# A change to a kernel

A Trainium2 kernel in Tile. Each change is traced through the code before it is run; then its result is given, and at the end why.

## The inputs

From the reference program:

~~~python
D_MODEL = 1024
BATCH = 1
SEQ = 512
DEPTH = 2
N_EVEN = (DEPTH + 1) // 2
N_ODD = DEPTH // 2
HEAD_DIM = 64
ATT_HEADS = D_MODEL // (2 * HEAD_DIM)
ATT_WIDTH = ATT_HEADS * HEAD_DIM
ROPE_DIM = HEAD_DIM // 4
ROPE_THETA = 500000.0
DILATED_BRANCHES = ((128, 1), (512, 4), (2048, 16))
ATT_BLOCK = 128
NEG_INF = -1e30
SSM_WIDTH = D_MODEL - ATT_WIDTH
SSM_GROUP = 16
SSM_GROUPS = SSM_WIDTH // SSM_GROUP
SSM_STATE = 64
EVEN_IN = 3 * ATT_WIDTH + SSM_WIDTH
LRU_WIDTH = D_MODEL
LRU_BLOCKS = 4
LRU_BLOCK_DIM = LRU_WIDTH // LRU_BLOCKS
CONV_WIDTH = 4
RG_C = 8.0
FFN_HIDDEN = -(-8 * D_MODEL // (3 * 256)) * 256
NORM_EPS = 1e-6
kernel_name = 'hybrid_dilated_attn_s5_rglru_block'
~~~

The reference program's inputs, by name, type and shape:

~~~text
x: float32 [1, 512, 1024]
positions: int32 [1, 512]
norm_mix_pre: float32 [2, 1024]
norm_mix_post: float32 [2, 1024]
norm_ffn_pre: float32 [2, 1024]
norm_ffn_post: float32 [2, 1024]
ev_w_in: float32 [1, 1024, 2048]
ev_w_out: float32 [1, 1024, 1024]
s5_a_re: float32 [1, 32, 64]
s5_a_im: float32 [1, 32, 64]
s5_log_dt: float32 [1, 32]
s5_b_re: float32 [1, 32, 64, 16]
s5_b_im: float32 [1, 32, 64, 16]
s5_c_re: float32 [1, 32, 16, 64]
s5_c_im: float32 [1, 32, 16, 64]
s5_d: float32 [1, 32, 16]
s5_w_glu: float32 [1, 512, 512]
od_w_in: float32 [1, 1024, 2048]
od_w_out: float32 [1, 1024, 1024]
rg_conv_w: float32 [1, 4, 1024]
rg_conv_b: float32 [1, 1024]
rg_w_r: float32 [1, 4, 256, 256]
rg_b_r: float32 [1, 1024]
rg_w_i: float32 [1, 4, 256, 256]
rg_b_i: float32 [1, 1024]
rg_lam: float32 [1, 1024]
ffn_w_gate: float32 [2, 1024, 2816]
ffn_w_up: float32 [2, 1024, 2816]
ffn_w_down: float32 [2, 2816, 1024]
~~~

## The kernel

This version passes the check below. Parts that the changes do not touch are left out, as marked.

~~~python
import heapq
import math
from contextlib import ExitStack
import numpy as np
import concourse.bass as bass
import concourse.tile as tile
from concourse import mybir
from concourse._compat import with_exitstack
F32 = mybir.dt.float32
F32R = mybir.dt.float32r
I32 = mybir.dt.int32
AF = mybir.ActivationFunctionType
ALU = mybir.AluOpType
PSUM = bass.MemoryType.PSUM
DRAM = bass.MemoryType.DRAM
P = 128
S = 512
D = 1024
NF = D // P
NT = S // P
HID = 2816
NH = HID // P
HEADS = 8
HD = 64
RH = 8
EPS = 1e-6
SG = 32
SP = 64
CH = 16
TC = 8
NK = S // TC
MAGIC = 12582912.0
S5_FIRST = 18000.0
S5_STEP = 7800.0
EV_TAIL = 4
EXTRA = 10
NORM_CS = (1400.0, 3000.0)
NORM_BC = (1500.0, 3000.0)
NORM_F = 1000.0
NDVE = 1
AT_D = 2
GLU_G = 10
GLU_P = 13
TURN = 9000.0
# ... lines 45 to 48 left out
GELU_A = 0.7978845608028654
GELU_B = 0.044715
def _split_const(v, bits):
    m, e = math.frexp(v)
    return math.ldexp(math.floor(math.ldexp(m, bits)), e - bits)
TWO_PI = 2.0 * math.pi
# ... lines 55 to 57 left out
PI_F = float(np.nextafter(np.float32(math.pi), np.float32(0)))
C_ID = 0
C_PERM = C_ID + P
C_BIAS = C_PERM + P
C_JR = C_BIAS + 512
C_FREQ = C_JR + 9
C_EYE16 = C_FREQ + RH
C_N = C_EYE16 + CH
# ... lines 66 to 89 left out
):
    nc = tc.nc
    dve, act, pool = nc.vector, nc.scalar, nc.gpsimd
    sb = ctx.enter_context(tc.tile_pool(name="sb", bufs=1))
    psum = ctx.enter_context(tc.tile_pool(name="psum", bufs=1, space=PSUM))
    dr = ctx.enter_context(tc.tile_pool(name="dr", bufs=1, space=DRAM))
    def dump(name, ap):
        if dbg is not None and name in dbg:
            nc.sync.dma_start(dbg[name], ap)
    sets = {}
    def share(**kw):
        for k, v in kw.items():
            sets[k] = list(v)
    def bank(name, use="main"):
        q = sets[use]
        q.append(q.pop(0))
        return psum.tile([P, 512], F32, tag=f"bank{q[-1]}", name=name)
    def side(name):
        return bank(name, "side")
# ... lines 109 to 112 left out
    def start(gen, delay=0.0):
        heapq.heappush(steps, (clock[0] + delay, seq[0], gen))
        seq[0] += 1
    def step_one():
        due, _, gen = heapq.heappop(steps)
        clock[0] = max(clock[0], due)
        try:
            start(gen, next(gen))
        except StopIteration:
            pass
    def tick():
        while steps and steps[0][0] <= clock[0]:
            step_one()
    def drain():
        while steps:
            step_one()
    in_order = [False]
    pe_order = [False]
    ready = set()
    def seq_of(ins):
        if in_order[0]:
            tc.keep_in_program_order(ins)
    class Products:
        def matmul(self, o, lhsT, rhs, start, stop):
            self.pin(nc.tensor.matmul(o, lhsT=lhsT, rhs=rhs, start=start, stop=stop))
            n = 1
            for s in rhs.shape[1:]:
                n *= s
            clock[0] += max(n, 128) * 4 / 2.4 if rhs.dtype == F32 else n / 2.4
        def pin(self, ins):
            if in_order[0] or pe_order[0]:
                tc.keep_in_program_order(ins)
        def transpose(self, o, i, ident):
            self.pin(nc.tensor.transpose(o, i, ident))
            clock[0] += P * 2 / 2.4
    pe = Products()
    HT = S // 2
    HS = [slice(0, HT), slice(HT, S)]
    places = [(sb, f"w{i}") for i in range(22)]
    retired = set()
    def place(nm, dtype, base=None):
        p = next(p for p in places if base is None or p[0] is base)
        places.remove(p)
        return p[0].tile([P, S], dtype, tag=p[1], name=nm), p
    def give(ps):
        places.extend(p for p in ps if p not in retired)
    def shaped(t, n):
        return t.rearrange("p (k n) -> p k n", n=n)
    class Raw:
        def __init__(self, nk, n, nm, src=None, base=None):
            self.n, self.step = n, S // n
            self.parts, self.places = [], []
            for i in range(0, nk, self.step):
                t, p = place(f"wraw_{nm}_{i}", F32, base)
                self.parts.append(shaped(t, n))
                self.places.append(p)
                if src is not None:
                    nc.sync.dma_start(self.parts[-1], src[:, i:i + self.step])
        def free(self):
            give(self.places)
    class Chunk:
# ... lines 174 to 196 left out
        def __call__(self, k):
            hi, lo = self.parts[k // self.step]
            return hi[:, k % self.step], lo[:, k % self.step]
        def free(self):
            give(self.places)
    def wchunk(src, nk, n, nm, **kw):
        return Chunk(Raw(nk, n, nm, src), nm, **kw)
    def wcols(w, c0, nk, nm, **kw):
        return wchunk(w[:, c0:c0 + P].rearrange("(k p) n -> p k n", p=P), nk, P, nm, **kw)
    def wrows(w, k0, nk, c0, nm, **kw):
        return wchunk(w[k0 * P:(k0 + nk) * P, c0:c0 + 512].rearrange("(k p) n -> p k n", p=P), nk, 512, nm, **kw)
    def wrows_cg(w, k0, nk, c0, nm, **kw):
        raw = Raw(nk, 512, nm)
        for k in range(nk):
            nc.sync.dma_start(raw.parts[k][:, 0], w[(k0 + k) * P:(k0 + k + 1) * P, c0:c0 + 512].rearrange(
                "(g c) n -> c g n", c=CH))
        return Chunk(raw, nm, **kw)
    def mm3(o, a, bhi, blo, first, last):
        ahi, alo = a
        pe.matmul(o, lhsT=ahi, rhs=bhi, start=first, stop=False)
        pe.matmul(o, lhsT=ahi, rhs=blo, start=False, stop=False)
        pe.matmul(o, lhsT=alo, rhs=bhi, start=False, stop=last)
        tick()
    cst = sb.tile([P, C_N], F32, name="cst")
    nc.sync.dma_start(cst[:, 0:P], consts[:, 0:P])
    tab_cm = tc.tile_pool(name="s5tab", bufs=1)
    tabp = tab_cm.__enter__()
    first_cm = tc.tile_pool(name="first", bufs=1)
    fp = first_cm.__enter__()
    xtok = [fp.tile([P, D], F32, name=f"xtok{t}") for t in range(NT)]
    vecs = [fp.tile([SP, P], F32, name=f"vec{i}") for i in range(2)]
    def load_x(t):
        nc.sync.dma_start(xtok[t], x[0, t * P:(t + 1) * P, :])
    vcol = {}
    def load_vecs(i, lst):
        row = 0
        for nm, ap in lst:
            f = ap.flatten_outer_dims() if len(ap.shape) > 2 else ap
            n = int(np.prod(ap.shape)) // P
            nc.sync.dma_start(vecs[i][row:row + n, :], f.rearrange("a (b c) -> (a b) c", c=P))
            vcol[nm] = i * SP + row
            row += n
        assert row == SP
    def s5_loads():
        rows = fp.tile([SG, 4, SP], F32, name="s5rows")
# ... lines 242 to 244 left out
        drow = fp.tile([SG, CH], F32, name="s5drow")
        nc.sync.dma_start(drow, s5_d[0])
        dt = fp.tile([P, SG], F32, name="s5dt0")
        nc.sync.dma_start(dt, s5_log_dt.partition_broadcast(P))
        cc = [fp.tile([P, 4, 2, SP], F32, name=f"s5cc{i}") for i in range(2)]
# ... lines 250 to 263 left out
    posi = sb.tile([NT, P], I32, name="posi")
# ... lines 265 to 267 left out
    ones = sb.tile([P, P], F32, name="ones")
    dve.memset(ones, 1.0)
    neghalf = sb.tile([P, NT], F32, name="neghalf")
    dve.memset(neghalf, -0.5)
    halfpi = sb.tile([P, 1], F32, name="halfpi")
    dve.memset(halfpi, math.pi / 2)
    sgn = sb.tile([P, 1], F32, name="sgn")
    dve.memset(sgn[0:SP], 1.0)
    dve.memset(sgn[SP:P], -1.0)
    cols = sb.tile([P, P], F32, name="cols")
    def turn_vecs(i):
        b = side(f"vps{i}")
        pe.transpose(b[:, 0:SP], vecs[i], ident[0:SP, 0:SP])
        dve.tensor_copy(cols[:, i * SP:(i + 1) * SP], b[:, 0:SP])
    def col(nm, i):
        r = vcol[nm] + i
        return cols[:, r:r + 1]
    turn_vecs(0)
    def rstd_of(ssum, n, nm, mark=lambda ins: None):
        t = sb.tile([P, n], F32, tag="rs_t", bufs=2, name=f"rst_{nm}")
        y = sb.tile([P, n], F32, tag="rs_y", bufs=2, name=f"rsy_{nm}")
        mark(dve.tensor_scalar(t, ssum, 1.0 / D, EPS, op0=ALU.mult, op1=ALU.add))
        mark(pool.tensor_tensor(y, t, neghalf[:, 0:n], op=ALU.pow))
        return y
    def col_sums(srcs, t0, n, nm, use="side"):
        b = bank(f"cs_{nm}", use)
        for t in range(n):
            ss = srcs(t0 + t)
            for i, s in enumerate(ss):
                pe.matmul(b[:, t:t + 1], lhsT=s, rhs=ones[:, 0:1], start=(i == 0), stop=(i == len(ss) - 1))
        return b[:, 0:n]
    def bcast_row(r, n, nm, use="side"):
        b = bank(f"bc_{nm}", use)
        for t in range(n):
            pe.matmul(b[:, t * P:(t + 1) * P], lhsT=r[:, t:t + 1].to_broadcast([P, P]), rhs=ident, start=True, stop=True)
        return b[:, 0:n * P]
    def bcast_sb(r, nm, use="side"):
        b = bcast_row(r, NT, nm, use)
        o = sb.tile([P, S], F32, tag="bcast", bufs=1, name=f"bcs_{nm}")
        act.activation(o, b, AF.Copy)
        return o
    xT = [sb.tile([P, S], F32, tag="xT", bufs=NF, name=f"xT_{f}") for f in range(NF)]
    def xg_tiles(nm):
        return ([sb.tile([P, S], F32R, tag="xh", bufs=NF, name=f"xh_{nm}{f}") for f in range(NF)],
                [sb.tile([P, S], F32R, tag="xl", bufs=NF, name=f"xl_{nm}{f}") for f in range(NF)])
    def pre_rstd(nm):
        accs = []
        for f in (0, 4, 1, 5, 2, 6, 3, 7):
            eng = dve if f < NF // 2 else pool
            if f % (NF // 2) == 0:
                accs.append(sb.tile([P, S], F32, tag="sqacc", bufs=2, name=f"sqacc_{nm}{f}"))
                act.activation(accs[-1], xT[f], AF.Square)
            else:
                q = sb.tile([P, S], F32, tag="sq", bufs=2, name=f"sq_{nm}{f}")
# ... lines 322 to 325 left out
    def out_proj(wget, ks, yh, yl, pname, layer, nm, otile, gname, glayer, ntail, tail_alloc, early):
        n = len(ks)
        o = []
        acc = sb.tile([P, S], F32, tag="sqacc", bufs=2, name=f"oacc_{nm}")
# ... lines 330 to 338 left out
        for i in range(4):
# ... lines 340 to 343 left out
            else:
                q = sb.tile([P, S], F32, tag="sq", bufs=2, name=f"osq_{nm}{i}")
# ... lines 346 to 367 left out
            def srcs(t):
                return [acc[:, t * P:(t + 1) * P], acc2[h][:, t % 2 * P:(t % 2 + 1) * P]]
# ... lines 370 to 375 left out
            def split_lo():
                f = late.pop(0)
                seq_of(dve.scalar_tensor_tensor(xl[f][:, HS[h]], xT[f][:, HS[h]], col(gname, glayer * NF + f),
                                                xh[f][:, HS[h]].bitcast(F32), op0=ALU.mult, op1=ALU.subtract))
# ... lines 380 to 396 left out
        for h in range(2):
            for i in range(4):
# ... lines 399 to 404 left out
                q = sb.tile([P, HT], F32, tag="sqh", bufs=2, name=f"oqs_{nm}{h}{i}")
# ... lines 406 to 417 left out
    def rows_of(w):
        return lambda k, c0, nm, **kw: wrows(w, k, 2, c0, nm, **kw)
    def x_split(src, h, l, g):
        act.activation(h, src, AF.Copy, scale=g)
        dve.scalar_tensor_tensor(l, src, g, h.bitcast(F32), op0=ALU.mult, op1=ALU.subtract)
    NFIRST = 4
    def first_cols(lst, nm):
        return [wcols(w, c0, NF, f"{nm}{i}", base=sb) for i, (w, c0) in enumerate(lst[:NFIRST])]
# ... lines 426 to 454 left out
    def run(gen, mid):
        next(gen)
        mid()
        for _ in gen:
            pass
    def ffn_cols(layer):
        return [(w[layer], n * P) for n in range(NH) for w in (ffn_w_gate, ffn_w_up)]
    def ffn_up(layer, xh, xl, first, nm, hp):
# ... lines 463 to 465 left out
        HK = NF // 2
        def mid():
            env["rb"] = bcast_sb(pre_rstd(nm), nm, "mid")
        def gated(gt, ut, n):
            dve.tensor_tensor(gt, gt, env["rb"], op=ALU.mult)
            act.activation(gt, gt, AF.Silu)
            pool.tensor_tensor(ut, ut, env["rb"], op=ALU.mult)
            h = hp.tile([P, S], F32, tag=f"hh{n}", name=f"hh_{nm}{n}")
            pool.tensor_tensor(h, ut, gt, op=ALU.mult)
            hidden.append(h)
        def out_tiles(n):
            return (sb.tile([P, S], F32, tag="gt", bufs=2, name=f"gt_{nm}{n}"),
                    sb.tile([P, S], F32, tag="ut", bufs=2, name=f"ut_{nm}{n}"))
        def evac(i, b):
            n = i // 2
            if i % 2 == 0:
                env[n] = out_tiles(n)
                dve.tensor_copy(env[n][0], b)
            else:
                act.activation(env[n][1], b, AF.Copy)
        heads = gemm_cols(cols2[:NFIRST], first, xh, xl, nm, evac)
        next(heads)
        def pair_weights(n, alloc=None, base=None):
            r0, r1 = [Raw(NF, P, f"{nm}{n}{i}", cols2[2 * n + i][0][:, n * P:(n + 1) * P].rearrange(
                "(k p) n -> p k n", p=P), base=base) for i in range(2)]
            (a11, a12), (a21, a22) = r0.parts, r1.parts
            rs = Raw(NF, P, f"s_{nm}{n}", base=base)
            rt = Raw(HK, P, f"t_{nm}{n}")
            (s1, s4), (s2,) = rs.parts, rt.parts
            pool.tensor_tensor(s1, a21, a22, op=ALU.add)
            pool.tensor_tensor(s2, s1, a11, op=ALU.subtract)
            pool.tensor_tensor(a21, a11, a21, op=ALU.subtract)
            pool.tensor_tensor(s4, a12, s2, op=ALU.subtract)
            return [Chunk(t, f"{nm}{n}{q}", alloc=alloc) for t, q in ((r0, "a"), (rs, "c"), (r1, "d"), (rt, "b"))]
# ... lines 500 to 502 left out
        wa, wc, wd, wb = pair_weights(
            NFIRST // 2, lambda name: hp.tile([P, S], F32R, tag=f"hh{next(own)}", name=name), sb)
        t1 = [(xh[k][:, HS[1]], xl[k][:, HS[1]]) for k in range(HK)]
        th, tl = [], []
        for k in range(HK):
            a = hp.tile([P, S], F32, tag=f"hh{7 + k % 2}", name=f"xa_{nm}{k}")
            b = hp.tile([P, S], F32, tag=f"hh{9 + k % 2}", name=f"xb_{nm}{k}")
# ... lines 510 to 517 left out
            h = hp.tile([P, 3, HT], F32R, tag="tq", bufs=8, name=f"th_{nm}{k}")
            l = hp.tile([P, 3, HT], F32R, tag="tq", bufs=8, name=f"tl_{nm}{k}")
# ... lines 520 to 528 left out
        X = {
# ... lines 530 to 536 left out
        def product(o, w2, k0, x):
            for k in range(HK):
                mm3(o, w2(k0 + k), x[k][0], x[k][1], k == 0, k == HK - 1)
        for n in range(NFIRST // 2, NH):
# ... lines 541 to 561 left out
            e = sb.tile([P, S], F32, tag="sq", bufs=2, name=f"pu_{nm}{n}")
            e2 = sb.tile([P, S], F32, tag="sqacc", bufs=2, name=f"pv_{nm}{n}")
# ... lines 564 to 574 left out
        for n in range(NH):
            if n < 4:
                h, _ = place(f"hi_{nm}{n}", F32R, hp)
            elif n < 16:
                h = sb.tile([P, S], F32R, tag="xh" if n < 12 else "xl", bufs=NF, name=f"hi_{nm}{n}")
            else:
                h = hp.tile([P, 3, HT], F32R, tag="tq", bufs=8, name=f"hi_{nm}{n}")
# ... lines 582 to 585 left out
            else:
                l = hp.tile([P, S], F32R, tag=f"hh{n - 1}", name=f"lo_{nm}{n}")
# ... lines 588 to 591 left out
    def spare(i, name):
        return sb.tile([P, S], F32, tag="gt" if i < 2 else "ut", bufs=2, name=name)
    def ffn(layer, xh, xl, first):
        with tc.tile_pool(name=f"hid{layer}", bufs=1) as hp:
# ... lines 596 to 598 left out
            def otile(i, name):
                if i < 4:
                    return spare(i, name)
                return hp.tile([P, S], F32, tag=f"hh{i - 1}", name=name)
            free = iter([21, 0, 1, 2, *range(7, 15)])
            def alloc(name):
                return hp.tile([P, S], F32R, tag=f"hh{next(free)}", name=name)
# ... lines 606 to 609 left out
    def ffn_last(xh, xl, first):
        hp = ctx.enter_context(tc.tile_pool(name="hid1", bufs=1))
# ... lines 612 to 627 left out
        def mm(t, h, k, w2):
            hi, lo = w2(h)
            tt = slice(t * P, t * P + P)
            o = banks[t][h]
            pe.matmul(o, lhsT=hh[k][:, tt], rhs=hi, start=(k == 0), stop=False)
            pe.matmul(o, lhsT=hh[k][:, tt], rhs=lo, start=False, stop=False)
            pe.matmul(o, lhsT=hl[k][:, tt], rhs=hi, start=False, stop=(k == NH - 1))
        def wdown(k):
            return wchunk(ffn_w_down[1][k * P:(k + 1) * P, :].rearrange("p (h n) -> p h n", n=S), 2, S, f"fo{k}")
# ... lines 637 to 644 left out
        for t in range(NT):
            ss = sb.tile([P, 2], F32, tag="ss", bufs=2, name=f"ss{t}")
            ys = []
            for h in range(2):
                for j in range(ntail):
                    mm(t, h, NH - ntail + j, tw[j])
                q = sb.tile([P, S], F32, tag="sq", bufs=2, name=f"fsq{t}{h}")
                act.activation(q, banks[t][h], AF.Square, accum_out=ss[:, h:h + 1])
                y = sb.tile([P, S], F32, tag="gt" if h else "ut", bufs=2, name=f"yo{t}{h}")
                dve.tensor_tensor(y, banks[t][h], grow[h], op=ALU.mult)
                ys.append(y)
            s1 = sb.tile([P, 1], F32, tag="s1", bufs=2, name=f"s1{t}")
# ... lines 657 to 661 left out
    def wrap(pl, a, n, nm, eng=None):
        eng = eng or dve
        k = pl.tile([P, n], F32, tag=f"wr{n}{'' if eng is dve else 'p'}", bufs=1, name=f"wr_{nm}")
# ... lines 665 to 669 left out
        else:
            t = pl.tile([P, n], F32, tag=f"wt{n}", bufs=1, name=f"wt_{nm}")
# ... lines 672 to 675 left out
    def sincos(pl, a, n, nm, sscale=1.0):
        s = pl.tile([P, n], F32, name=f"sin_{nm}")
        c = pl.tile([P, n], F32, name=f"cos_{nm}")
        act.activation(s, a, AF.Sin, scale=sscale)
        dve.scalar_tensor_tensor(a, a, -1.0, a, op0=ALU.mult, op1=ALU.max)
        act.activation(c, a, AF.Sin, scale=-1.0, bias=halfpi)
        return s, c
    def exp_exact(pl, a, n, nm):
        t = pl.tile([P, n], F32, name=f"ex_t_{nm}")
        k = pl.tile([P, n], F32, name=f"ex_k_{nm}")
        e = pl.tile([P, n], F32, name=f"ex_e_{nm}")
# ... lines 687 to 698 left out
    GP = 4
    def s5_turn(lp):
# ... lines 701 to 704 left out
        d2 = fp.tile([SG, CH, 2], F32, name="s5drow2")
# ... lines 706 to 709 left out
        d = lp.tile([P, SG // GP], F32, name="s5d")
        dve.tensor_copy(d, b[:, 64:72])
        ar = fp.tile([P, SG], F32, name="s5ar")
        dve.tensor_copy(ar, b[:, 0:SG])
        ai = fp.tile([P, SG], F32, name="s5ai")
        dve.tensor_copy(ai, b[:, SG:2 * SG])
        s5_raw.update(ar=ar, ai=ai)
        T = {"d": d}
        bt = [lp.tile([P, SG, CH], F32, tag=f"s5b{i}", name=f"s5b{i}") for i in range(2)]
# ... lines 719 to 722 left out
        cT = [lp.tile([P, SG, CH], F32, name=f"s5cT{i}") for i in range(2)]
# ... lines 724 to 730 left out
    def s5_params(lp, T):
        with tc.tile_pool(name="s5t", bufs=1) as tp:
            ar, ai, dt = s5_raw["ar"], s5_raw["ai"], s5_raw["dt"]
            edt, _, _ = exp_exact(tp, dt, SG, "dt")
            lam = tp.tile([P, SG], F32, name="s5lam")
            dve.tensor_tensor(lam, ar, edt, op=ALU.mult)
            th = tp.tile([P, SG], F32, name="s5th")
# ... lines 738 to 740 left out
            def outer(o, c, r, n, eng=None):
                (eng or dve).tensor_tensor(o.rearrange("p (g j) -> p g j", j=n), c.unsqueeze(2).to_broadcast([P, SG, n]),
                                  r.unsqueeze(1).to_broadcast([P, SG, n]), op=ALU.mult)
            la = tp.tile([P, SG * 9], F32, name="s5la")
            outer(la, lam, jr, 9)
            mag, mp, ms = exp_exact(tp, la, SG * 9, "mag")
            ph = tp.tile([P, SG * 9], F32, name="s5ph")
            outer(ph, th, jr, 9)
            wrap(tp, ph, SG * 9, "ph")
            ph8 = tp.tile([P, SG], F32, name="s5ph8")
            pool.tensor_scalar(ph8, th, 8.0, None, op0=ALU.mult)
            wrap(tp, ph8, SG, "ph8", pool)
            for nm, src in (("b", ph8), ("a", None)):
                pk = tp.tile([P, SG * 9], F32, name=f"s5pk{nm}")
# ... lines 755 to 758 left out
                ph64 = tp.tile([P, SG], F32, tag="s5ph64", name=f"s5ph64{nm}")
# ... lines 760 to 764 left out
            sh = tp.tile([P, SG], F32, name="s5sh")
# ... lines 766 to 768 left out
            r8 = lp.tile([P, SG], F32, name="s5r8")
            dve.tensor_copy(r8, m3[:, :, 8])
            T["r8"] = r8
            em = tp.tile([P, SG], F32, name="s5em")
            s1 = ms.rearrange("p (g j) -> p g j", j=9)[:, :, 1]
            p1 = mp.rearrange("p (g j) -> p g j", j=9)[:, :, 1]
            nr = tp.tile([P, SG], F32, name="s5nr")
# ... lines 776 to 784 left out
            den = tp.tile([P, SG], F32, name="s5den")
            den2 = tp.tile([P, SG], F32, name="s5den2")
# ... lines 787 to 790 left out
            qr = tp.tile([P, SG], F32, name="s5qr")
            qi = tp.tile([P, SG], F32, name="s5qi")
            qt = tp.tile([P, SG], F32, name="s5qt")
# ... lines 794 to 802 left out
            a1 = lp.tile([P, SG, 9], F32, name="s5a1")
            a2 = lp.tile([P, SG, 9], F32, name="s5a2")
            act.activation(a1[H0], c3[H0], AF.Copy)
            act.activation(a1[H1], s3[H1], AF.Copy, scale=-1.0)
            act.activation(a2[H0], s3[H0], AF.Copy, scale=-1.0)
            act.activation(a2[H1], c3[H1], AF.Copy, scale=-1.0)
            mr = tp.tile([P, SG, TC], F32, name="s5mr")
            mi = tp.tile([P, SG, TC], F32, name="s5mi")
            mt = tp.tile([P, SG, TC], F32, name="s5mt")
            qrb = qr.unsqueeze(2).to_broadcast([P, SG, TC])
            qib = qi.unsqueeze(2).to_broadcast([P, SG, TC])
            cr, sr = c3[:, :, 0:TC], s3[:, :, 0:TC]
            dve.tensor_tensor(mr, cr, qrb, op=ALU.mult)
            dve.tensor_tensor(mt, sr, qib, op=ALU.mult)
            dve.tensor_tensor(mr, mr, mt, op=ALU.subtract)
            dve.tensor_tensor(mi, cr, qib, op=ALU.mult)
            dve.tensor_tensor(mt, sr, qrb, op=ALU.mult)
            dve.tensor_tensor(mi, mi, mt, op=ALU.add)
            m1 = lp.tile([P, SG, TC], F32, name="s5m1")
            m2 = lp.tile([P, SG, TC], F32, name="s5m2")
            act.activation(m1[H0], mr[H0], AF.Copy)
            act.activation(m1[H1], mi[H1], AF.Copy)
            act.activation(m2[H0], mi[H0], AF.Copy, scale=-1.0)
            act.activation(m2[H1], mr[H1], AF.Copy)
            T.update(a1=a1, a2=a2, m1=m1, m2=m2)
        return T
    W4 = GP * NK
    def s5_tables(lp, T, pc):
        gs = slice(pc * GP, pc * GP + GP)
        gm = lp.tile([P, GP, 9, CH], F32, tag="s5gm", bufs=3, name=f"s5gm{pc}")
        tm = lp.tile([P, GP, 9, CH], F32, tag="s5tm", name=f"s5tm{pc}")
        def cb(i):
            return T["c"][i][:, gs].unsqueeze(2).to_broadcast([P, GP, 9, CH])
        def ab(n):
            return T[n][:, gs].unsqueeze(3).to_broadcast([P, GP, 9, CH])
        em = lp.tile([P, GP, CH, TC], F32, tag="s5em", bufs=3, name=f"s5em{pc}")
        tn = lp.tile([P, GP, CH, TC], F32, tag="s5tn", name=f"s5tn{pc}")
        def bb(i):
            return T["b"][i][:, gs].unsqueeze(3).to_broadcast([P, GP, CH, TC])
        def mb(n):
            return T[n][:, gs].unsqueeze(2).to_broadcast([P, GP, CH, TC])
        pool.tensor_tensor(em, bb(0), mb("m1"), op=ALU.mult)
        pool.tensor_tensor(tn, bb(1), mb("m2"), op=ALU.mult)
        pool.tensor_tensor(gm, cb(0), ab("a1"), op=ALU.mult)
        pool.tensor_tensor(tm, cb(1), ab("a2"), op=ALU.mult)
        dve.tensor_tensor(em, em, tn, op=ALU.add)
        dve.tensor_tensor(gm, gm, tm, op=ALU.add)
        cs = lp.tile([P, GP, 8, 8], F32, tag="s5cs", bufs=2, name=f"s5cs{pc}")
        sn = lp.tile([P, GP, 8, 8], F32, tag="s5sn", bufs=2, name=f"s5sn{pc}")
        t2 = lp.tile([P, GP, 8, 8], F32, tag="s5x2", bufs=2, name=f"s5t2{pc}")
        def ka(n):
            return T[n][:, gs, 0:8].unsqueeze(3).to_broadcast([P, GP, 8, 8])
        def kb(n):
            return T[n][:, gs, 0:8].unsqueeze(2).to_broadcast([P, GP, 8, 8])
        dve.tensor_tensor(cs, ka("ca"), kb("cb"), op=ALU.mult)
        dve.tensor_tensor(t2, ka("sa"), kb("sb"), op=ALU.mult)
        dve.tensor_tensor(cs, cs, t2, op=ALU.subtract)
        t3 = lp.tile([P, GP, 8, 8], F32, tag="s5x3", name=f"s5t3{pc}")
        pool.tensor_tensor(sn, ka("sa"), kb("cb"), op=ALU.mult)
        pool.tensor_tensor(t3, ka("ca"), kb("sb"), op=ALU.mult)
        pool.tensor_tensor(sn, sn, t3, op=ALU.add)
        return em, gm, cs.rearrange("p g a b -> p (g a b)"), sn.rearrange("p g a b -> p (g a b)")
    def swapped(lp, src, nm):
        o = lp.tile([P, W4], F32, tag="s5sw", bufs=2, name=f"s5x{nm}")
        for h in range(2):
            nc.scalar.dma_start(o[h * SP:(h + 1) * SP], src[(1 - h) * SP:(2 - h) * SP])
        return o
    def s5_piece(lp, T, pc, ud, st):
        q, g0 = pc // 2, pc % 2 * GP
        if g0 == 0:
            u = lp.tile([P, 8, NK], F32, tag="s5u", bufs=3, name=f"s5u{q}")
            nc.sync.dma_start(u, ud.rearrange("(g c) (i k) -> (c i) g k", c=CH, i=TC))
            st["u", q] = u
            st["ys", q] = lp.tile([P, 8, NK], F32, tag="s5ys", bufs=2, name=f"s5ys{q}")
        u, ys = st["u", q], st["ys", q]
        em, gm, cs, sn = s5_tables(lp, T, pc)
        yield S5_E
        bw = lp.tile([P, GP, P], F32, tag="s5bw", bufs=1, name=f"s5bw{pc}")
# ... lines 881 to 888 left out
        ws = lp.tile([P, W4], F32, tag="s5x1", bufs=2, name=f"s5ws{pc}")
        act.activation(ws, b[:, 0:W4], AF.Copy)
        wx = swapped(lp, ws, f"w{pc}")
        t = lp.tile([P, W4], F32, tag="s5x2", bufs=2, name=f"s5t{pc}")
# ... lines 893 to 895 left out
        gs = lp.tile([P, W4], F32, tag="s5x1", bufs=2, name=f"s5g{pc}")
# ... lines 897 to 901 left out
        zs = lp.tile([P, 15, CH], F32, tag="s5zs", name=f"s5zs{pc}")
        pool.memset(zs[:, 0:7], 0.0)
        b = bank(f"s5zps{pc}", "s5z")
        for g in range(GP):
            pe.matmul(b[32 * g:32 * g + 32, 0:P], lhsT=em[:, g].rearrange("p c i -> p (c i)")[:, 0:P:4],
                      rhs=gm[:, g, 0:TC, :].rearrange("p j c -> p (j c)"), start=True, stop=True)
        act.activation(zs[:, 7:].rearrange("p j c -> p (j c)"), b[:, 0:P], AF.Copy)
        dve.scalar_tensor_tensor(zs[:, 7], cst[:, C_EYE16:C_EYE16 + CH], T["d"][:, pc:pc + 1], zs[:, 7],
                                 op0=ALU.mult, op1=ALU.add)
        st["zps"] += 1
        tt = lp.tile([P, GP, P], F32, tag="s5tt", bufs=2, name=f"s5tt{pc}")
        for g in range(GP):
            z1 = zs[32 * g:32 * g + 32:2].rearrange("e l c -> e (l c)")[:, 0:P]
            nc.sync.dma_start(tt[:, g, :], bass.AP(z1.tensor, z1.offset, [list(z1.ap)[0], [CH, TC], [1, P]]))
        gx = swapped(lp, gs, f"g{pc}")
        t = lp.tile([P, W4], F32, tag="s5x2", bufs=2, name=f"s5t2{pc}")
        dve.tensor_tensor(t, sn, gx, op=ALU.mult)
        dve.tensor_tensor(gs, cs, gs, op=ALU.mult)
        xs = lp.tile([P, GP, NK], F32, tag="s5xs", bufs=2, name=f"s5xs{pc}")
        dve.memset(xs[:, :, 0:1], 0.0)
        g3 = gs.rearrange("p (g k) -> p g k", g=GP)
        t3 = t.rearrange("p (g k) -> p g k", g=GP)
        dve.tensor_tensor(xs[:, :, 1:NK], g3[:, :, 0:NK - 1], t3[:, :, 0:NK - 1], op=ALU.subtract)
        yield S5_Y
        yb = bank(f"s5y{pc}", "s5y")
# ... lines 927 to 932 left out
        if g0:
            yd = dr.tile([P, S], F32, name=f"yd{q}")
            nc.sync.dma_start(yd, ys.rearrange("p g k -> p (g k)"))
            y = sb.tile([P, S], F32, tag="sq" if q < 2 else "sqacc", bufs=2, name=f"s5yf{q}")
            nc.sync.dma_start(y.rearrange("p (j k) -> p j k", j=TC),
                              yd.rearrange("(j c) (g k) -> (c g) j k", c=CH, g=8))
            st["yf", q] = y
    def even_layer():
        w = ev_w_in[0]
        xh, xl = xg_tiles("m0")
        ub = [bank(f"ub{i}") for i in range(4)]
        for h in range(2):
# ... lines 945 to 961 left out
            if h == 0:
                T = s5_turn(tabp)
                turn_vecs(1)
        ssum = sb.tile([P, NT], F32, name="ssum0")
        sx = sb.tile([P, NT], F32, name="sx0")
        for t in range(NT):
            for h, s in enumerate((ssum, sx)):
                j = sb.tile([P, S], F32, tag="sq", bufs=2, name=f"xsq{t}{h}")
                act.activation(j, xtok[t][:, h * 512:(h + 1) * 512], AF.Square, accum_out=s[:, t:t + 1])
        dve.tensor_tensor(ssum, ssum, sx, op=ALU.add)
        r1 = rstd_of(ssum, NT, "m0")
        rq = sb.tile([P, NT], F32, name="rq")
        dve.tensor_scalar(rq, r1, -0.125, None, op0=ALU.mult)
        r = sb.tile([P, NT], F32, name="r0")
# ... lines 976 to 978 left out
        for q in range(4):
            up = sb.tile([P, TC, NK], F32, tag="gt" if q < 2 else "ut", bufs=2, name=f"up{q}")
            dve.tensor_tensor(up.rearrange("p i k -> p k i")[:, :, ::-1], ub[q].rearrange("p (k i) -> p k i", i=TC),
                              rb.rearrange("p (k i) -> p k i", i=TC), op=ALU.mult)
            ud = dr.tile([P, S], F32, name=f"ud{q}")
            nc.sync.dma_start(ud, up.rearrange("p i k -> p (i k)"))
# ... lines 985 to 988 left out
        with tc.tile_pool(name="even", bufs=1) as lp:
# ... lines 990 to 992 left out
    def even_body(w, xh, xl, r, rq, uds, T, lp):
        share(qkv=(4, 0, 1, 2, 3), s5z=(5,), s5w=(6,), s5y=(7,), turn=(2,))
        posf = sb.tile([P, HT], F32, tag="sqh", bufs=2, name="posf")[0:NT, 0:P]
# ... lines 996 to 998 left out
        posc = lp.tile([P, NT], F32, name="posc")
        dve.tensor_copy(posc, b[:, 0:NT])
        ang = lp.tile([P, NT * RH], F32, name="ang")
# ... lines 1002 to 1004 left out
        rsn, rcs = sincos(lp, ang, NT * RH, "rope")
        st = {"zps": 0}
        for pc in range(8):
            start(s5_piece(lp, T, pc, uds[pc // 2], st), S5_FIRST + S5_STEP * pc)
        def qkv_gemm(s, at_k=lambda k: None):
            banks = [bank(f"qkv{s}{t}", "qkv") for t in range(NT)]
# ... lines 1011 to 1024 left out
            for t in range(NT):
                of = lp.tile([P, S], F32, tag="av", bufs=4, name=f"v{t}") if s == 2 else spare(t, f"qk{s}{t}")
                o = of.rearrange("p (h d) -> p h d", d=HD)
                act.activation(of, banks[t], AF.Copy, scale=(rq if s == 0 else r)[:, t:t + 1])
                ts.append(o)
                if s < 2:
# ... lines 1031 to 1033 left out
                    tm = [lp.tile([P, HEADS, RH], F32, tag=f"rp{i}", bufs=1, name=f"rp{i}_{s}{t}") for i in range(4)]
# ... lines 1035 to 1037 left out
                    dve.tensor_tensor(tm[3], t1, sbb, op=ALU.mult)
                    dve.tensor_tensor(t1, tm[0], tm[1], op=ALU.subtract)
                    dve.tensor_tensor(t2, tm[2], tm[3], op=ALU.add)
            return ts
        def turned(ts, s, out):
            yield TURN
            for hp in range(4):
                b = bank(f"tr{s}{hp}", "turn")
                for t in range(NT):
                    pe.transpose(b[:, t * P:(t + 1) * P],
                                 ts[t][:, 2 * hp:2 * hp + 2, :].rearrange("p h d -> p (h d)"), ident)
                o = lp.tile([P, S], F32, tag="qkT", bufs=8, name=f"qkT{s}{hp}")
                act.activation(o, b, AF.Copy)
                out.append(o)
                yield 700.0
        yh, yl = [], []
        late = {}
        def attention(qb, hp, ls, obs):
            nk = (qb + 1) * P
            svs = []
            for e in range(2):
                hs = slice(e * HD, e * HD + HD)
                sp = bank(f"asc{qb}{hp}{e}", "score")
                pe.matmul(sp[:, 0:nk], lhsT=qT[hp][hs, qb * P:(qb + 1) * P], rhs=kT[hp][hs, 0:nk],
                          start=True, stop=True)
                sv = sb.tile([P, S], F32, tag="xh", bufs=NF, name=f"asv{qb}{hp}{e}")
                mn = lp.tile([P, 1], F32, tag="amn", bufs=4, name=f"amn{qb}{hp}{e}")
                dve.tensor_tensor_reduce(sv[:, 0:nk], sp[:, 0:nk], cst[:, C_BIAS + 512 - nk:C_BIAS + 512], 1.0, 3e38,
                                         ALU.add, ALU.min, accum_out=mn)
                with tc.issue_after(late["gelu"]) if "gelu" in late else ExitStack():
                    late["exp"] = act.activation(sv[:, 0:nk], sv[:, 0:nk], AF.Exp, scale=-1.0, bias=mn,
                                                 accum_out=ls[:, 2 * hp + e:2 * hp + e + 1]).ins
                svs.append(sv)
            yield 1
            pts = []
            for e in range(2):
                pb = bank(f"apt{qb}{hp}{e}", "turn")
                for kb in range(qb + 1):
                    pe.transpose(pb[:, kb * P:(kb + 1) * P], svs[e][:, kb * P:(kb + 1) * P], ident)
                pt = sb.tile([P, S], F32, tag="xl", bufs=NF, name=f"apT{qb}{hp}{e}")
                if e:
                    act.activation(pt[:, 0:nk], pb[:, 0:nk], AF.Copy)
                else:
                    dve.tensor_copy(pt[:, 0:nk], pb[:, 0:nk])
                pts.append(pt)
            yield 2
            ob = obs[qb]
            for kb in range(qb + 1):
                for e in range(2):
                    pe.matmul(ob[e * HD:e * HD + HD, hp * P:(hp + 1) * P], lhsT=vt[kb][:, 2 * hp + e, :],
                              rhs=pts[e][:, kb * P:(kb + 1) * P], start=(kb == 0), stop=(kb == qb))
            if hp < 3:
                return
            rl = lp.tile([P, HEADS], F32, tag="arl", bufs=2, name=f"arl{qb}")
            dve.reciprocal(rl, ls)
            rb = bank(f"arb{qb}", "turn")
            for f in range(4):
                for e in range(2):
                    pe.matmul(rb[e * HD:e * HD + HD, f * P:(f + 1) * P],
                              lhsT=rl[:, 2 * f + e:2 * f + e + 1].to_broadcast([P, HD]), rhs=ident, start=True, stop=True)
            rs = sb.tile([P, S], F32, tag="xh", bufs=NF, name=f"ars{qb}")
            act.activation(rs, rb, AF.Copy)
            of = sb.tile([P, S], F32, tag="xh", bufs=NF, name=f"aot{qb}")
            dve.tensor_tensor(of, ob, rs, op=ALU.mult)
            qs = slice(qb * P, (qb + 1) * P)
            for f in range(4):
                o = of[:, f * P:(f + 1) * P]
                act.activation(yh[f][:, qs], o, AF.Copy)
                dve.tensor_tensor(yl[f][:, qs], o, yh[f][:, qs].bitcast(F32), op=ALU.subtract)
        qT, kT = [], []
        start(turned(qkv_gemm(0), 0, qT))
# ... lines 1109 to 1116 left out
        def scores(i):
            qb, hp = units[i]
            if qb not in lss:
                lss[qb] = lp.tile([P, HEADS], F32, tag="als", bufs=2, name=f"als{qb}")
            live[i] = attention(qb, hp, lss[qb], obs)
            next(live[i])
        def at_k(k):
            if k >= NF - AT_D:
                if k == NF - AT_D:
                    while len(kT) < 4 or st["zps"] < 8:
                        step_one()
                    share(score=(1, 5))
                scores(k - NF + AT_D)
        vt = qkv_gemm(2, at_k)
        share(turn=(0, 4), att=(2,), glu=(3, 6, 7, 0))
        for f in range(4):
            yh.append(sb.tile([P, S], F32R, tag="xl", bufs=NF, name=f"yh{f}"))
            yl.append(sb.tile([P, S], F32R, tag="gt" if f < 2 else "ut", bufs=2, name=f"yl{f}"))
        gb, yf = [], []
        def glu():
            gw = [wrows_cg(s5_w_glu[0], k0, 2, 0, f"glu{k0}", view=lambda a: a.rearrange("p (q c g) -> p q g c", g=8, c=CH))
                  for k0 in (0, 2)]
            gh, gl, ps = [], [], []
            with tc.issue_after(late["exp"]):
                for q in range(4):
                    yf.append(st["yf", q])
                    late["gelu"] = act.activation(yf[q], yf[q], AF.Gelu_apprx_tanh).ins
            for q in range(4):
                h, p = place(f"glh{q}", F32R)
                l, p2 = place(f"gll{q}", F32R)
                ps += [p, p2]
                act.activation(h, yf[q], AF.Copy)
                dve.tensor_tensor(l, yf[q], h.bitcast(F32), op=ALU.subtract)
# ... lines 1150 to 1152 left out
            for i in range(4):
                if i == 3:
                    while len(live) < len(units) or any(live.values()):
                        yield
                gb.append(bank(f"glu{i}", "glu"))
                for k in range(4):
                    mm3(gb[i], [a[:, i * P:(i + 1) * P] for a in gw[k // 2](k % 2)], gh[k], gl[k], k == 0, k == 3)
                    yield
            for w2 in gw:
# ... lines 1162 to 1164 left out
        for i in range(AT_D, len(units) + AT_D + 1):
            if i < len(units):
                scores(i)
            if i == GLU_G:
                while ("yf", 3) not in st:
                    step_one()
                next(fill)
# ... lines 1172 to 1186 left out
        for i in range(4):
            sg = lp.tile([P, S], F32, tag="s5tt", bufs=2, name=f"glsg{i}")
            act.activation(sg, gb[i], AF.Sigmoid)
            yo = lp.tile([P, S], F32, tag="s5em", bufs=3, name=f"glyo{i}")
            dve.tensor_tensor(yo.rearrange("p (k i) -> p i k", i=TC), yf[i].rearrange("p (i k) -> p i k", i=TC),
                              sg.rearrange("p (i k) -> p i k", i=TC), op=ALU.mult)
            h = lp.tile([P, S], F32R, tag="qkT", bufs=8, name=f"yh{4 + i}")
            l = lp.tile([P, S], F32R, tag="qkT", bufs=8, name=f"yl{4 + i}")
            act.activation(h, yo, AF.Copy)
            dve.tensor_tensor(l, yo, h.bitcast(F32), op=ALU.subtract)
            yh.append(h)
            yl.append(l)
        def otile(i, name):
            if i < 4:
                return lp.tile([P, S], F32, tag="s5gm" if i < 3 else "s5bw", bufs=3 if i < 3 else 1, name=name)
            return lp.tile([P, S], F32, tag="av", bufs=4, name=name)
        def wget(k, c0, nm, **kw):
            return (wrows if k < 4 else wrows_cg)(ev_w_out[0], k, 2, c0, nm, **kw)
        dead = iter([(lp, t, b) for t, b in (("s5u", 3), ("s5u", 3), ("s5ys", 2), ("s5ys", 2))] + [(lp, t, 1) for t in ("s5tm", "s5tn")]
                    + [(tabp, t, 1) for t in ("s5b0", "s5b1")])
        def alloc(name):
            pl, tag, bufs = next(dead)
            return pl.tile([P, S], F32R, tag=tag, bufs=bufs, name=name)
        return out_proj(wget, list(range(NF)), yh, yl, "p0", 0, "mo0", otile, "g1", 0, EV_TAIL,
                        alloc, lambda: first_cols(ffn_cols(0), "f0"))
    def odd_cols():
        return [(od_w_in[0], f * P) for f in range(NF)]
    def odd_layer(xh, xl, first):
        with tc.tile_pool(name="odd", bufs=1) as lp:
            return odd_body(xh, xl, first, lp)
    def odd_body(xh, xl, first, lp):
        w = od_w_in[0]
        lam = cols[:, vcol["lam"]:vcol["lam"] + NF]
        la = lp.tile([P, NF], F32, name="la")
        dve.scalar_tensor_tensor(la, lam, -1.0, lam, op0=ALU.mult, op1=ALU.min)
        le, _, _ = exp_exact(lp, la, NF, "lam")
        l2 = lp.tile([P, NF], F32, name="l2")
        dve.tensor_scalar(l2, le, 2.0, None, op0=ALU.add)
        dve.reciprocal(l2, l2)
        dve.tensor_tensor(le, le, l2, op=ALU.mult)
        dve.tensor_tensor(l2, le, le, op=ALU.mult)
        lt = lp.tile([P, NF], F32, name="lt")
# ... lines 1229 to 1232 left out
        sp8 = lp.tile([P, NF], F32, name="sp8")
        nsp8 = lp.tile([P, NF], F32, name="nsp8")
# ... lines 1235 to 1240 left out
        def mid():
            env["rb"] = bcast_sb(pre_rstd("m1"), "m1", "mid")
        def conv(f, b):
            xp = lp.tile([P, S + 3], F32, tag="xp", bufs=2, name=f"xp{f}")
            dve.memset(xp[:, 0:3], 0.0)
            dve.tensor_tensor(xp[:, 3:], b, env["rb"], op=ALU.mult)
            c = lp.tile([P, S], F32, tag="xc", bufs=NF, name=f"xc{f}")
            act.activation(c, xp[:, 3:], AF.Identity, scale=col("cw", 3 * NF + f), bias=col("cb", f))
            for j in range(3):
                dve.scalar_tensor_tensor(c, xp[:, j:j + S], col("cw", j * NF + f), c, op0=ALU.mult, op1=ALU.add)
            h = lp.tile([P, S], F32R, tag="ch", bufs=NF, name=f"ch{f}")
            l = lp.tile([P, S], F32R, tag="cl", bufs=NF, name=f"cl{f}")
            act.activation(h, c, AF.Copy)
            dve.tensor_tensor(l, c, h.bitcast(F32), op=ALU.subtract)
            xc.append(c)
            ch.append(h)
# ... lines 1257 to 1262 left out
        def gates(blk):
# ... lines 1264 to 1267 left out
            for n in range(2):
                f = blk * 2 + n
                for i, bn in enumerate(("br", "bi")):
# ... lines 1271 to 1274 left out
                    if i == 0:
                        t = lp.tile([P, S], F32, tag="gr", bufs=NF, name=f"gr{f}")
                        gr.append(t)
                    else:
                        t = sb.tile([P, S], F32, tag="ut", bufs=2, name=f"gi{f}")
                    last["sig"] = act.activation(t, b, AF.Sigmoid, bias=col(bn, f)).ins
                pool.tensor_tensor(xc[f], xc[f], t, op=ALU.mult)
            w2.free()
        def recurrence():
            with tc.issue_after(last["sig"]):
                for f in range(NF):
                    a = lp.tile([P, S], F32, tag="ga", bufs=NF, name=f"ga{f}")
                    act.activation(a, gr[f], AF.Exp, scale=nsp8[:, f:f + 1])
                    last["exp"] = act.activation(gr[f], gr[f], AF.Tanh, scale=sp8[:, f:f + 1]).ins
                    al.append(a)
            with tc.issue_after(last["exp"]):
                for f in range(NF):
                    m = sb.tile([P, S], F32, tag="sq", bufs=2, name=f"lm{f}")
                    pool.tensor_tensor(m, al[f], al[f], op=ALU.mult)
                    dve.scalar_tensor_tensor(gr[f], m, 1.0, gr[f], op0=ALU.add, op1=ALU.mult)
                    last["sqrt"] = act.activation(gr[f], gr[f], AF.Sqrt).ins
            for f in range(NF):
                dve.tensor_tensor(gr[f], gr[f], xc[f], op=ALU.mult)
                dve.tensor_tensor_scan(xc[f], al[f], gr[f], 0.0, op0=ALU.mult, op1=ALU.add)
        def gate_product(f):
            w2 = wcols(w, D + f * P, NF, f"gg{f}")
            b = bank(f"gg{f}")
            for k in range(NF):
                mm3(b, w2(k), xh[k], xl[k], k == 0, k == NF - 1)
            w2.free()
            return b
        def gate_out(f, b):
            g = sb.tile([P, S], F32, tag="gt", bufs=2, name=f"gg{f}")
            dve.tensor_tensor(g, b, env["rb"], op=ALU.mult)
            with tc.issue_after(last["sqrt"]):
                act.activation(g, g, AF.Gelu_apprx_tanh)
            dve.tensor_tensor(g, g, xc[f], op=ALU.mult)
            h = lp.tile([P, S], F32R, tag="ch", bufs=NF, name=f"y1h{f}")
            l = lp.tile([P, S], F32R, tag="cl", bufs=NF, name=f"y1l{f}")
            act.activation(h, g, AF.Copy)
            dve.tensor_tensor(l, g, h.bitcast(F32), op=ALU.subtract)
            yh.append(h)
            yl.append(l)
# ... lines 1318 to 1328 left out
        def otile(i, name):
            if i < 4:
                return spare(i, name)
            return lp.tile([P, S], F32, tag="gr", bufs=NF, name=name)
        free = iter(["ga"] * 8 + ["xc"] * 4)
        def alloc(name):
            return lp.tile([P, S], F32R, tag=next(free), bufs=NF, name=name)
# ... lines 1336 to 1349 left out
_INS = ['x', 'positions', 'norm_mix_pre', 'norm_mix_post', 'norm_ffn_pre', 'norm_ffn_post',
# ... lines 1351 to 1353 left out
_OUTS = [((1, 512, 1024), 'float32')]
def kernel(**inputs):
# ... lines 1356 to 1362 left out
    for name, a in [(n, inputs[n]) for n in _INS] + [("consts", _constants())]:
        a = _np.ascontiguousarray(a)
        arrays[f"in_{name}_dram"] = a
        args.append(nc.dram_tensor(f"in_{name}_dram", a.shape, _mybir.dt.from_np(a.dtype), kind="ExternalInput").ap())
    for i, (shape, dtype) in enumerate(_OUTS):
        dt = _mybir.dt.from_np(_np.dtype(dtype))
        args.append(nc.dram_tensor(f"out_{i}_dram", shape, dt, kind="ExternalOutput").ap())
    with _tile.TileContext(nc, schedule_with_timeline_sim=True) as tc:
        hybrid_trunk(tc, *args)
    r = _run(nc, [arrays], core_ids=[0])
# ... lines 1373 to 1375 left out
~~~

## The check

Each version is built for the chip and then run in the instruction-level simulator with its race detector on. The run must end, and the outputs must be finite and agree with the reference within bounds. A version can fail by a data race, a semaphore race, a deadlock, NaN or inf, wrong values, a read of memory that it has not written, or a refusal by the build. The simulator fills memory that was never written with NaN and refuses most reads of bytes that still belong to an earlier tile. Tile gives a tile its slot at its first write; tiles of one tag take their slots in the order in which the code first writes them, while other ready work may be reordered; a deadlock over slots is found when the kernel is built.

## Change 1, to the kernel above

~~~diff
--- before.py
+++ after.py
@@ -1064,9 +1064,8 @@
                 mn = lp.tile([P, 1], F32, tag="amn", bufs=4, name=f"amn{qb}{hp}{e}")
                 dve.tensor_tensor_reduce(sv[:, 0:nk], sp[:, 0:nk], cst[:, C_BIAS + 512 - nk:C_BIAS + 512], 1.0, 3e38,
                                          ALU.add, ALU.min, accum_out=mn)
-                with tc.issue_after(late["gelu"]) if "gelu" in late else ExitStack():
-                    late["exp"] = act.activation(sv[:, 0:nk], sv[:, 0:nk], AF.Exp, scale=-1.0, bias=mn,
-                                                 accum_out=ls[:, 2 * hp + e:2 * hp + e + 1]).ins
+                late["exp"] = act.activation(sv[:, 0:nk], sv[:, 0:nk], AF.Exp, scale=-1.0, bias=mn,
+                                             accum_out=ls[:, 2 * hp + e:2 * hp + e + 1]).ins
                 svs.append(sv)
             yield 1
             pts = []
@@ -1137,16 +1136,19 @@
             gw = [wrows_cg(s5_w_glu[0], k0, 2, 0, f"glu{k0}", view=lambda a: a.rearrange("p (q c g) -> p q g c", g=8, c=CH))
                   for k0 in (0, 2)]
             gh, gl, ps = [], [], []
-            with tc.issue_after(late["exp"]):
-                for q in range(4):
-                    yf.append(st["yf", q])
-                    late["gelu"] = act.activation(yf[q], yf[q], AF.Gelu_apprx_tanh).ins
             for q in range(4):
+                y = st["yf", q]
+                t = lp.tile([P, S], F32, tag="s5tt", bufs=2, name=f"gel{q}")
+                pool.tensor_tensor(t, y, y, op=ALU.mult)
+                dve.scalar_tensor_tensor(t, t, 1.0 / GELU_B, y, op0=ALU.add, op1=ALU.mult)
+                act.activation(t, t, AF.Tanh, scale=GELU_A * GELU_B)
+                dve.scalar_tensor_tensor(y, t, 1.0, y, op0=ALU.add, op1=ALU.mult)
+                yf.append(y)
                 h, p = place(f"glh{q}", F32R)
                 l, p2 = place(f"gll{q}", F32R)
                 ps += [p, p2]
-                act.activation(h, yf[q], AF.Copy)
-                dve.tensor_tensor(l, yf[q], h.bitcast(F32), op=ALU.subtract)
+                act.activation(h, yf[q], AF.Copy, scale=0.5)
+                dve.scalar_tensor_tensor(l, yf[q], 0.5, h.bitcast(F32), op0=ALU.mult, op1=ALU.subtract)
                 gh.append(h)
                 gl.append(l)
             yield
@@ -1186,10 +1188,11 @@
         share(side=(6, 7), main=(1, 2, 3, 4, 5, 0))
         for i in range(4):
             sg = lp.tile([P, S], F32, tag="s5tt", bufs=2, name=f"glsg{i}")
-            act.activation(sg, gb[i], AF.Sigmoid)
+            with tc.issue_after(late["exp"]):
+                act.activation(sg, gb[i], AF.Sigmoid)
             yo = lp.tile([P, S], F32, tag="s5em", bufs=3, name=f"glyo{i}")
-            dve.tensor_tensor(yo.rearrange("p (k i) -> p i k", i=TC), yf[i].rearrange("p (i k) -> p i k", i=TC),
-                              sg.rearrange("p (i k) -> p i k", i=TC), op=ALU.mult)
+            dve.scalar_tensor_tensor(yo.rearrange("p (k i) -> p i k", i=TC), yf[i].rearrange("p (i k) -> p i k", i=TC), 0.5,
+                                     sg.rearrange("p (i k) -> p i k", i=TC), op0=ALU.mult, op1=ALU.mult)
             h = lp.tile([P, S], F32R, tag="qkT", bufs=8, name=f"yh{4 + i}")
             l = lp.tile([P, S], F32R, tag="qkT", bufs=8, name=f"yl{4 + i}")
             act.activation(h, yo, AF.Copy)
~~~

### Trace

1. The diff in order.
 - Hunk 1, `attention`: `issue_after(late["gelu"])` around the `AF.Exp` activation goes. Operands `sv`, `mn` and `ls` are unchanged.
 - Hunk 2, `glu`: `Gelu_apprx_tanh` and its `issue_after(late["exp"])` go. In their place stand one Pool product, two DVE ops, a `Tanh`, and four new tiles `gel{q}` on `lp` tag `s5tt`, bufs 2, [128, 512] F32. The split into `h`/`l` takes a factor 0.5.
 - Hunk 3, gating tail: each `Sigmoid` gets `issue_after(late["exp"])`, and the final product becomes a `scalar_tensor_tensor` with 0.5.
 - No PSUM bank, manual semaphore or pool size is altered.

2. Names. `late["gelu"]` is no longer set. The printed readers of it were the `with` line in hunk 1, now removed. The `late.pop(0)` in `out_proj` belongs to that function and is a list. Old lines 1172 to 1186 are left out in part, so a read there cannot be excluded or assumed. `GELU_A` and `GELU_B` are module constants (0.79788..., 0.044715). `t` and `y` are locals of `glu`. The diff context shows that the only lines after `gl.append(l)` and before the MM loop are the `yield`, so nothing there picks up a rebound name. `ExitStack` becomes unused in `attention`, which is harmless.

3. Arithmetic, for y = 1.
 - The Pool op gives t = 1.
 - `(t + 1/GELU_B) * y` gives 1 + 22.3639 = 23.3639.
 - The tanh argument is 23.3639 × 0.79788 × 0.044715 = 0.83356, and A(y + By³) = 0.79788 × 1.044715 = 0.83356, the same.
 - tanh is about 0.6824, so `(t + 1) * y` is 1.6824, twice gelu(1) = 0.8412. Hence `y` now holds 2·gelu.

4. Is every reader of the doubled value halved? `h` is written by `AF.Copy, scale=0.5`. `l` is `0.5*yf - h`, with op0 mult and op1 subtract, so h + l = gelu. The final product is `(yf*0.5)*sg`. The matmuls read `gh`, `gl`. All printed readers are covered; 0.5 is exact, so `l` holds the same residual as before up to the rounding of the new gelu.

5. Does the new formula lose accuracy? For strongly negative y, `1 + tanh` cancels, leaving an absolute error near 1e-7·|y|. That is below what matters to a later product. The ScalarE page of the Trainium skill gives tanh a 4 ULP budget. At y = 0 the chain yields 0. For large |y| tanh saturates at ±1; y³ overflows fp32 only beyond about 1e12. No NaN or inf arises from finite input.

6. Who writes `st["yf", q]` before the Pool read? In `s5_piece`, with `g0` nonzero (pc = 1, 3, 5, 7), the DMA into `y` is traced before `st["yf", q] = y`. The caller runs `while ("yf", 3) not in st: step_one()` before `next(fill)`. Piece 7 starts at S5_FIRST + 7·S5_STEP, the last of the eight. Could q = 0, 1 or 2 be missing while q = 3 is present? The old `glu` fetched the same four keys at the same point. On the printed lines, every piece yields the same stages, with starts 7800 apart, so pieces finish in order. The DMA to Pool dependency is an ordinary tracked one on the tile.

7. Slots of `s5tt`. Writers in code order: `s5tt0` to `s5tt7`, then `gel0` to `gel3`, then `glsg0` to `glsg3`; all are 512 floats, 2048 bytes per partition, bufs 2, so no space is added.
 - First: is any `s5tt{pc}` traced after `gel0`? `tt` is made in the stage before `yield S5_Y`, and piece 7 has passed beyond it when `("yf", 3)` exists, so no.
 - `gel0` takes the slot of `s5tt6`, whose readers are in piece 6 and already traced. `gel1` follows `s5tt7`.
 - Middle: `gel2` needs `gel0` released. Its last reader is the second DVE op of q = 0, which needs the `Tanh` of q = 0 and nothing later.
 - Last: `glsg0` needs `gel2` released, and `glsg3` needs `glsg1` released by the product of i = 1.
 Every wait points backwards, so no cycle forms.

8. Can the in-place ops race? `t` is in0 and out of the first DVE op with the same access pattern; `y` is in1 and out of the second. Each element is read at its own position. The VectorE page says an op with two tensors cannot use the split 2-port mode, so the half-range hazard of that mode does not apply. The next op on DVE is separated by the `Tanh`, and `y` from the second DVE op into the DVE residual op passes through `h`, written by ScalarE; the direct read-after-write is also a tile dependency that Tile tracks.

9. Engine legality. The Pool op reads and writes SBUF only: `y` sits in `sb`, `t` in `lp`. All tiles span partitions 0 to 127, so the two SBUF inputs of each DVE op start in the same quadrant. `Tanh` with an immediate scale is already used in `recurrence`. `scalar_tensor_tensor` with a bitcast in1 and an F32R output matches `x_split`.

10. Is the final product legal with its views? Output `p (k i) -> p i k` has two free dims, 8 of step 1 and 64 of step 8. Inputs have 8 of step 64 and 64 of step 1. Shapes agree at [128, 8, 64], and 0.5 is an fp32 immediate. The Trainium skill does not state the dimension limit of this instruction. Two free dims is a modest demand, but this is a small remaining doubt.

11. Ordering edges. Before, exps traced after the gelu waited for it and the gelu waited for an earlier exp. Removing both drops only ScalarE issue order, no data dependency: `Exp` reads `sv`/`mn`, the gelu chain reads `yf`. The table set matters only for loads, which the ScalarE page says the back end inserts before an activation that needs one.

12. New edge on `Sigmoid`. `late["exp"]` is bound, since `scores` ran many times before the tail, and it names the last traced exp. `glu` reaches bank i = 3 only when `len(live)` equals `len(units)` and no generator remains, so all exps precede the sigmoids. An exp depends on scores and biases, never on `gb` or `sg`, so the edge closes no loop. `gb[i]` is read as before, after its matmuls.

13. `place` calls: h and l for four q give eight places, as before. `wrows_cg` weights are taken first, as before. `yf` keeps its `sq`/`sqacc` slots until the tail product, as before; nothing new uses those tags.

14. Weighing. No step found a fault. The riskiest new access is the reuse of `s5tt` by `gel0` and `gel1` over the last S5 tiles; it is closed by `while ("yf", 3) not in st: step_one()`, which traces all their readers first. Left over are the unseen lines around 1172 and the three-dimensional operands of the new product. The forecast is a pass.

Verdict before the run: it passes the check (chance of passing: 92 in 100).

### Result

The version passed the check.

## Why change 1 passed

A near version produced NaN or inf:

~~~text
NonfiniteError: dt.float32@gel0_2368_set:[[512, 128], [1, 512]]_acted has 1 nonfinite elements, 0.00152587890625%
~~~

From that version to this one (the hunks that bear on the fault; 3 others are left out):

~~~diff
--- before.py
+++ after.py
@@ -1141,14 +1142,12 @@
                 pool.tensor_tensor(t, y, y, op=ALU.mult)
                 dve.scalar_tensor_tensor(t, t, 1.0 / GELU_B, y, op0=ALU.add, op1=ALU.mult)
-                act.activation(t, t, AF.Exp, scale=-2.0 * GELU_A * GELU_B)
-                dve.tensor_scalar(t, t, 1.0, None, op0=ALU.add)
-                dve.reciprocal(t, t)
-                pool.tensor_tensor(y, y, t, op=ALU.mult)
+                act.activation(t, t, AF.Tanh, scale=GELU_A * GELU_B)
+                dve.scalar_tensor_tensor(y, t, 1.0, y, op0=ALU.add, op1=ALU.mult)
                 yf.append(y)
                 h, p = place(f"glh{q}", F32R)
                 l, p2 = place(f"gll{q}", F32R)
                 ps += [p, p2]
-                act.activation(h, yf[q], AF.Copy)
-                dve.tensor_tensor(l, yf[q], h.bitcast(F32), op=ALU.subtract)
+                act.activation(h, yf[q], AF.Copy, scale=0.5)
+                dve.scalar_tensor_tensor(l, yf[q], 0.5, h.bitcast(F32), op0=ALU.mult, op1=ALU.subtract)
                 gh.append(h)
                 gl.append(l)
~~~

The rule comes from the arithmetic of the code: a bounded function of the cubic argument keeps every intermediate finite, an exponential of it does not.

The near version wrote `act.activation(t, t, AF.Exp, scale=-2.0 * GELU_A * GELU_B)`. Its exponent is -1.59577·(y + 0.044715·y³). fp32 exp overflows above about 88.7, which is reached near y = -10.1; at y = -10 the exponent is still about 87.3.

The message names `gel0` after an activation with 0.00152587890625% nonfinite. Of 128 × 512 = 65536 elements that is exactly one. One strongly negative S5 output in q = 0 likely caused it; its value is not printed. The following `reciprocal` would have turned inf into 0, but the checker stops at the intermediate.

Here `act.activation(t, t, AF.Tanh, scale=GELU_A * GELU_B)` stays within ±1. `dve.scalar_tensor_tensor(y, t, 1.0, y, ...)` then gives twice the gelu. The factor is removed by `scale=0.5` for `h`, by 0.5 in `l`, and by 0.5 in the `yo` product.

The new `s5tt` tiles are also safe: `while ("yf", 3) not in st: step_one()` precedes `next(fill)`, so the S5 users of that tag are traced first.

On a chip. No chip run of this version is shown, and a pass in the simulator leaves that open.

The trace in hindsight. The forecast was right. Step 5 decided it: tanh saturates at ±1 and the cubic overflows only beyond about 1e12, so no inf arises. Steps 3 and 4 close the doubled value.

Step 9 is false in "`Tanh` with an immediate scale is already used in `recurrence`": that call has `scale=sp8[:, f:f + 1]`, a per-partition pointer operand.

Step 6 took finishing order from the starts 7800 apart, while the values of `S5_E` and `S5_Y` are left out. Step 2 left lines after `next(fill)` open. The pass settles both doubts for this build, and step 10's doubt about the two-free-dim views of the final product for the builder and simulator.

To carry over. When an activation is rebuilt from `Exp` or `Tanh`, work out the largest argument of each sign and check every intermediate for overflow, even where a later reciprocal would hide it; then check that each reader of a scaled result carries the factor.
